# A change to a kernel

A Trainium2 kernel in raw Bass for eight cores. Each change is traced through the code before it is run; then its result is given, and at the end why.

## The inputs

From the reference program:

~~~python
D_MODEL = 1024
BATCH = 1
SEQ = 512
DEPTH = 1
CTX_LEN = 256
GRID_W = 64
A_HEADS = 8
A_DH = 64
A_DV = 2 * A_DH
A_WIDTH = A_HEADS * A_DV
H_HEADS = 8
H_DK = 128
H_DV = 128
H_WIDTH = H_HEADS * H_DV
CHUNK = 64
Q_BLOCK = 128
ROPE_BASE = 10000.0
EPS = 1e-6
IN_COLS = (
    ("attn_k", A_HEADS * 2 * A_DH),
    ("attn_v", A_WIDTH),
    ("hgrn_i", H_WIDTH),
    ("hgrn_f_fwd", H_HEADS * H_DK),
    ("hgrn_f_bwd", H_HEADS * H_DK),
    ("attn_q", A_HEADS * 2 * A_DH),
    ("hgrn_q", H_HEADS * H_DK),
    ("attn_z", A_WIDTH),
    ("hgrn_z", H_WIDTH),
    ("merge_gate", 2 * D_MODEL),
)
IN_WIDTH = (4 * A_HEADS * A_DH + A_WIDTH + H_WIDTH + 3 * H_HEADS * H_DK
            + A_WIDTH + H_WIDTH + 2 * D_MODEL)
kernel_name = "hybrid_diffattn_hgrn2_dit_layer"
_drawn_inputs = setup_inputs
def setup_inputs(seed: int = 0) -> dict:
    key = jax.random.key(seed)
    ks = jax.random.split(key, 24)
    D = D_MODEL
    def nrm(k, shape, s):
        return jax.random.normal(k, shape, jnp.float32) * s
    return {
        "x": nrm(ks[0], (BATCH, SEQ, D), 1.0),
        "c": nrm(ks[1], (BATCH, D), 1.0),
        "ctx": nrm(ks[2], (BATCH, CTX_LEN, D), 1.0),
        "c_ctx": nrm(ks[3], (D,), 1.0),
        "w_mod": nrm(ks[4], (DEPTH, D, 3 * D), D ** -0.5),
        "b_mod": nrm(ks[5], (DEPTH, 3 * D), 0.02),
        "norm_gain": 1.0 + nrm(ks[6], (DEPTH, D), 0.02),
        "w_in": nrm(ks[7], (DEPTH, D, IN_WIDTH), D ** -0.5),
        "q_norm_gain": 1.0 + nrm(ks[8], (DEPTH, A_DH), 0.02),
        "k_norm_gain": 1.0 + nrm(ks[9], (DEPTH, A_DH), 0.02),
        "lambda_q1": nrm(ks[10], (DEPTH, A_DH), 0.1),
        "lambda_k1": nrm(ks[11], (DEPTH, A_DH), 0.1),
        "lambda_q2": nrm(ks[12], (DEPTH, A_DH), 0.1),
        "lambda_k2": nrm(ks[13], (DEPTH, A_DH), 0.1),
        "subln_gain": 1.0 + nrm(ks[14], (DEPTH, A_DV), 0.02),
        "hgrn_lb_fwd": nrm(ks[15], (DEPTH + 1, H_HEADS * H_DK), 0.5),
        "hgrn_lb_bwd": nrm(ks[16], (DEPTH + 1, H_HEADS * H_DK), 0.5),
        "hgrn_norm_gain": 1.0 + nrm(ks[17], (DEPTH, H_DV), 0.02),
        "w_br_attn": nrm(ks[18], (DEPTH, A_WIDTH, D), A_WIDTH ** -0.5),
        "w_br_hgrn": nrm(ks[19], (DEPTH, H_WIDTH, D), H_WIDTH ** -0.5),
        "w_out": nrm(ks[20], (DEPTH, D, D), D ** -0.5),
    }
def setup_inputs(seed=0):
    import zlib
    import numpy as np
    out = dict(_drawn_inputs(seed))
    spreads = {}
    factors = {'b_mod': 3.099,
     'norm_gain': 7.153,
     'q_norm_gain': 8.0,
     'k_norm_gain': 8.0,
     'lambda_q1': 8.0,
     'lambda_q2': 4.428,
     'subln_gain': 8.0,
     'hgrn_lb_fwd': 8.0,
     'hgrn_lb_bwd': 8.0,
     'hgrn_norm_gain': 8.0}
    for name, (base, spread) in spreads.items():
        noise = np.random.default_rng([zlib.crc32(name.encode()), seed]).standard_normal(out[name].shape)
        drawn = base * np.exp(spread * noise) if base else spread * noise
        out[name] = jnp.asarray(drawn.astype(out[name].dtype))
    for name, factor in factors.items():
        out[name] = (out[name] * factor).astype(out[name].dtype)
    return out
~~~

## The kernel

This version passes the check below. Parts that the changes do not touch are left out, as marked.

~~~python
from contextlib import ExitStack
import concourse.bass as bass
from concourse import mybir
F32 = mybir.dt.float32
F32R = mybir.dt.float32r
I32 = mybir.dt.int32
ALU = mybir.AluOpType
ACT = mybir.ActivationFunctionType
AX = mybir.AxisListType
CORES = 8
P = 128
D = 1024
KB = D // P
# ... lines 14 to 16 left out
TOK = TL // CORES
NEAR = TL // 2 - TOK
FAR = TL // 2
TILES = T // P
HEADS = 8
# ... lines 22 to 27 stand in the diff
KBLOCKS = 3 * D // UC
EPS = 1e-6
GRID_W = 64
LAM_INIT = 0.8 - 0.6
COL = {"k": 0, "v": 1024, "i": 2048, "f": 3072, "b": 4096, "q": 5120, "hq": 6144, "zA": 7168, "zH": 8192,
       "gA": 9216, "gH": 10240}
# ... lines 34 to 43 left out
MOD = [("mod", u) for i in range(D // UC) for u in (i, D // UC + i)]
TAIL = units_of("v", "wbh", "wba", "wo")
OWN = MOD + units_of("hq", "q", "zH", "zA", "gA", "gH") + TAIL
FINISHED = ("hq", "q", "zH", "zA", "gA", "gH", "gv", "i", "wbh", "wba", "wo")
def first_steps():
    steps, waiting, own = [], [], iter(units_of("hq", "q", "zH", "zA", "gA", "gH"))
    def step(*what):
        steps.append(what)
        while waiting:
            steps.append(("join",) + waiting.pop())
    def product():
        what = next(own)
        step("own", *what)
        waiting.append(what)
# ... lines 58 to 83 left out
    steps.append(("join",) + waiting.pop())
    return steps
STEPS = first_steps()
UNITS = list(MOD)
# ... lines 88 to 96 left out
PLAIN = [n for n, (m, u) in enumerate(UNITS) if m == "i"]
SPLIT = [n for n, (m, u) in enumerate(UNITS) if m in ("f", "b", "k") or (m, u) in OWN]
FIRST_TAIL = SPLIT.index(UNITS.index(TAIL[0]))
RAW = []
for _n, _unit in enumerate(UNITS):
    _t = _n - (len(UNITS) - len(TAIL))
    if _unit in MOD:
        RAW.append((0, 1, 2, RING)[_n % 4])
    elif _t >= 0 and _t % 4 == 3:
        RAW.append(RING if _t == 3 else RING + 1)
# ... lines 107 to 119 stand in the diff
    def __call__(self, ins):
        self.n += 1
        ins.then_inc(self.sem, 1)
        self.eng.wait_ge(self.sem, self.n)
def hybrid_layer(nc, a, out):
    with ExitStack() as ctx:
        def sem(name):
            return ctx.enter_context(nc.semaphore(name))
        top = [(nc.sbuf_base + 63) // 64 * 64]
        def place(name, shape, dt=F32, offset=None):
            size = 4
            for d in shape[1:]:
                size *= d
            if offset is None:
                offset = top[0]
                top[0] += (size + 31) // 32 * 32
            return nc.alloc_sbuf_tensor_at(name, shape, dt, offset=offset)
        small = place("small", [P, SMALL_COLS])
        masks = place("masks", [TOK, LEVELS + 1, TOK], I32)
        wraw = [place(f"wraw{i}", [P, KB, UC]) for i in range(RING)]
        prod = place("prod", [P, 2, UC])
# ... lines 141 to 145 left out
        zg = {"zH": place("zH_out", [P, HO]), "zA": place("zA_out", [P, HO]), "gH": hq,
              "gA": small[:, SMALL["pairs"].start:SMALL["pairs"].start + HO]}
        ones = place("ones", [P, P])
# ... lines 149 to 154 left out
        epsv, lamv, gqs, gAs, lame = (vecs[:, 0:1], vecs[:, 1:2], vecs[:, 2:3], vecs[:, 3:4], vecs[:, 4:6])
# ... lines 156 to 196 left out
        yHL = place("yHL", [P, KB, 2, TOK], F32R, offset=top[0] - 4096)
# ... lines 198 to 203 left out
        yH = place("yH", [P, HO], offset=A0)
        yA = place("yA", [P, HO], offset=A0 + 2048)
        mT = place("mT", [P, HO], offset=A0 + 4096)
        mH = place("mH", [P, HO], offset=A0 + 6144)
        yAL = place("yAL", [P, KB, 2, TOK], F32R, offset=A0 + 8192)
# ... lines 209 to 214 left out
        mHL = place("mHL", [P, KB, 2, TOK], F32R, offset=top[0] - 6144)
        KT = top[0]
        xt = place("xt", [P, TILES, D])
        qsq, qroot, qu, qcos, qsin, qr = (place(n, [P, HO], offset=KT + 2048 * i) for i, n in enumerate(
            ("qsq", "qroot", "qu", "qcos", "qsin", "qr")))
        gate_f = place("gate_f", [P, 2, HO], offset=KT + 12288)
        gate_k = place("gate_k", [P, 2, HO], offset=KT + 16384)
        gate_q = place("gate_q", [P, 2, HO], offset=KT + 20480)
        kT = place("kT", [P, HEADS, T], offset=KT)
        sumA = [place(f"sumA{k}", [P, HEADS, 2, TOK], F32R, offset=o) for k, o in enumerate(
# ... lines 225 to 231 stand in the diff
        cc = c["cc"].rearrange("p (k c) -> p k c", c=2)
        PS = ctx.enter_context(nc.psum_tensor("PS", [P, 8, 512], F32))
        ps = [PS[:, i, :] for i in range(8)]
        def two(i):
            return PS[:, i:i + 2, :].rearrange("p a b -> p (a b)")
# ... lines 237 to 243 stand in the diff
        dve_chain, act_chain, pool_chain = sem("dve_chain"), sem("act_chain"), sem("pool_chain")
        sig_c, sc_ready, mod_final = sem("sig_c"), sem("sc_ready"), sem("mod_final")
        ssx_ready, rrx_ready, diag_ready = sem("ssx_ready"), sem("rrx_ready"), sem("diag_ready")
        xT_ready, xT_copied, xT_last, h_ready = sem("xT_ready"), sem("xT_copied"), sem("xT_last"), sem("h_ready")
        h_hi, h_even, h_odd = sem("h_hi"), sem("h_even"), sem("h_odd")
        lb_ready, om_ready = sem("lb_ready"), sem("om_ready")
        lam_ready, lame_ready = sem("lam_ready"), sem("lame_ready")
        f_ready, b_ready, f_copied, b_copied = sem("f_ready"), sem("b_ready"), sem("f_copied"), sem("b_copied")
        silu_ready, kp_ready = sem("silu_ready"), sem("kp_ready")
        at_ready, at_copied = sem("at_ready"), sem("at_copied")
        qss_ready, qroot_ready, qu_ready = sem("qss_ready"), sem("qroot_ready"), sem("qu_ready")
        qrot_ready, qcos_ready, qbd_ready = sem("qrot_ready"), sem("qcos_ready"), sem("qbd_ready")
        mix_ready, mix_used, levels_ready, intra_used = (sem("mix_ready"), sem("mix_used"), sem("levels_ready"),
                                                         sem("intra_used"))
        kblk_ready, kblk_copied, ssn_ready, rrn_ready = (sem("kblk_ready"), sem("kblk_copied"), sem("ssn_ready"),
                                                         sem("rrn_ready"))
        u_ready, kn_ready = sem("u_ready"), sem("kn_ready")
        kT_ready, kT_copied = sem("kT_ready"), sem("kT_copied")
        ATh_ready, ATl_ready = sem("ATh_ready"), sem("ATl_ready")
        hk_ready, hkh_copied, hkl_copied = sem("hk_ready"), sem("hkh_copied"), sem("hkl_copied")
        sum_ready, sum_copied, sum_lower = sem("sum_ready"), sem("sum_copied"), sem("sum_lower")
        s_ready, max_ready, exp_ready, c_ready = sem("s_ready"), sem("max_ready"), sem("exp_ready"), sem("c_ready")
# ... lines 266 to 272 stand in the diff
            what, u = UNITS[n]
            if what in ("f", "b"):
                m, c0, w = a["w_" + what], u * P, P
            elif what == "mod":
                m, c0, w = a["w_mod"], u * UC, UC
            elif what == "gv":
                m, c0, w = a["w_mod"], 2 * D + u * UC, UC
            elif what in ("wbh", "wba", "wo"):
# ... lines 281 to 284 left out
        def h_wait(eng, k):
            eng.wait_ge(h_odd if k % 2 else h_even, k // 2 + 1)
        def raw_wait(eng, n):
            eng.wait_ge(raw_in[RAW[n]], 16 * RAW[:n + 1].count(RAW[n]))
        def index(*unit):
            return UNITS.index(unit)
        def split_index(*unit):
            return SPLIT.index(index(*unit))
# ... lines 293 to 300 stand in the diff
                eng.wait_ge(kblk_ready, 3 * u + 3)
            elif what in ("f", "b"):
# ... lines 303 to 308 stand in the diff
        @block.sync
        def _(sp):
            sp.dma_start(small[:], a["small"]).then_inc(small_in, 16)
            for i in range(TILES // 2):
# ... lines 313 to 315 left out
            for n in range(len(UNITS)):
                before = BEFORE[n]
                if before is not None:
                    if before in SPLIT:
                        lo_wait(sp, SPLIT.index(before))
                    elif before in PLAIN:
                        sp.wait_ge(plain_used, PLAIN.index(before) + 1)
                    else:
                        sp.wait_ge(gacc_ready, UNITS[before][1] + 1)
                if RAW[n] >= RING and n >= len(MOD):
                    sp.wait_ge(sum_ready, KB if RAW[n] == RING else 2 * KB)
                src, w = unit_source(n)
                sp.dma_start(wraw[RAW[n]][:, :, 0:w], src).then_inc(raw_in[RAW[n]], 16)
# ... lines 329 to 334 left out
            for i, ks in enumerate((slice(0, 6), slice(6, KB))):
                sp.wait_ge(out_ready, i + 1)
                sp.dma_start(out[:, ks, :],
                             mT[:].rearrange("p (k t) -> p k t", k=KB)[:, ks, :]).then_inc(out_done[i], 16)
# ... lines 339 to 341 left out
        def _(pe):
            mm = nc.tensor.matmul
# ... lines 344 to 347 left out
            def product(what, u, both):
                o = OWN.index((what, u))
                m = split_index(what, u)
                lo_wait(pe, m)
                if o >= 2:
                    pe.wait_ge(prod_copied, o - 1)
                dst = ps[3 + o % 2][:, 0:UC]
                for k in range(KB):
                    mm(dst, both(k), split_buffer(m)[:, 0, k, :], start=(k == 0), stop=False)
                    last = mm(dst, both(k), split_buffer(m)[:, 1, k, :], start=False, stop=(k == KB - 1))
                last.then_inc(prod_ready, 1)
            def mod_product(u):
                o = OWN.index(("mod", u))
                m = split_index("mod", u)
                lo_wait(pe, m)
                if o >= 2:
                    pe.wait_ge(prod_copied, o - 1)
                dst = ps[3 + o % 2][0:4, 0:UC]
# ... lines 366 to 369 left out
                last.then_inc(prod_ready, 1)
            def mod_join(u):
                o = OWN.index(("mod", u))
                pair = o // 2
                pe.wait_ge(prod_copied, o + 1)
                if pair >= 2:
                    pe.wait_ge(mod_final, pair - 1)
                for cb in range(2):
                    j = 2 * (2 * (o % 2) + cb)
                    last = mm(ps[2 if pair % 2 else 7][:, j:j + 2], prod[0:4, o % 2, cb * P:(cb + 1) * P],
                              c["parts"][0:4, :], start=True, stop=True)
                last.then_inc(joined, 1)
            def join(what, u):
                o = OWN.index((what, u))
# ... lines 384 to 401 stand in the diff
                              start=True, stop=True)
                last.then_inc(joined, 1)
            def own_h(k):
                return hown[:, k, :, :].rearrange("p a t -> p (a t)")
            def scan_values(u):
                n = index("i", u)
                raw_wait(pe, n)
                if u == 0:
                    pe.wait_ge(own_free, FINISHED.index("i"))
# ... lines 411 to 415 left out
                last.then_inc(plain_used, 1)
            def attention_values(u):
                o = OWN.index(("v", u))
                m = split_index("v", u)
                lo_wait(pe, m)
                pe.wait_ge(prod_copied, o - 1)
                for cb in range(2):
                    dst = ps[3 + o % 2][:, cb * UC:(cb + 1) * UC].rearrange("p (a c) -> p a c", a=2)
                    for k in range(KB):
                        if u == 0 and cb == 0:
                            pe.wait_ge(sum_lower, k + 1)
                        last = mm(dst, sumA[k][:, 2 * u + cb, :, :].rearrange("p a t -> p (a t)"),
                                  split_buffer(m)[:, :, k, cb * P:(cb + 1) * P], start=(k == 0), stop=(k == KB - 1))
                last.then_inc(prod_ready, 1)
            def gate_f_logits(h):
                m = split_index("f", h)
                lo_wait(pe, m)
# ... lines 433 to 454 left out
            def scan_scores(h):
# ... lines 456 to 462 left out
                for t in range(TILES):
                    rows = slice(TOK, P) if t == 0 else slice(0, P)
                    dst = ps[6][rows, t * TOK:(t + 1) * TOK]
# ... lines 466 to 553 left out
            for i in range(2 * TILES):
# ... lines 555 to 558 left out
                for k in range(KB):
                    src = hT[:, k, part, t * P:(t + 1) * P].bitcast(F32)
# ... lines 561 to 573 left out
            def scores(h):
# ... lines 575 to 578 left out
                mm(ps[b + 1][:, 0:T - 512], qbd[:, h, :], kT[:, h, 512:T], start=True, stop=True).then_inc(s_ready, 1)
# ... lines 580 to 592 left out
            for d in range(KB):
                if d > 0:
                    scores(d)
                if d == 6:
                    pe.wait_ge(own_free, FINISHED.index("gv"))
                    pe.wait_ge(gacc_ready, 4)
                    for u in range(4):
                        for cb in range(2):
                            last = mm(ps[7][:, 2 * u + cb:2 * u + cb + 1], gacc[:, u, cb * P:(cb + 1) * P],
                                      ones[:, 0:1], start=True, stop=True)
                    last.then_inc(gv_ready, 1)
# ... lines 604 to 616 stand in the diff
            scan_values(1)
            pe.wait_ge(wTh_ready, HEADS)
            pe.wait_ge(wTl_ready, HEADS)
            for d in range(KB):
                token_sums(d, KB + d, wTh, wTl)
# ... lines 622 to 650 stand in the diff
            f = nc.scalar.activation
            def split_hi(m):
                n = SPLIT[m]
                w = P if UNITS[n][0] in ("f", "b") else UC
                raw_wait(act, n)
                j = m - FIRST_TAIL
                if j == 1:
                    act.wait_ge(plain_used, len(PLAIN))
                elif 0 <= j < len(wtail):
                    act.wait_ge(sum_ready, KB + {0: 3, 2: 6}.get(j, KB))
                elif m >= SLOTS:
                    split_wait(act, m - (SLOTS if m < FIRST_TAIL else len(wtail)))
                f(split_buffer(m)[:, 0, :, 0:w], wraw[RAW[n]][:, :, 0:w], ACT.Copy).then_inc(hi_ready, 1)
# ... lines 664 to 667 left out
            def prod_copy(what, u):
                o = OWN.index((what, u))
                rows = slice(0, 4 if what == "mod" else P)
                act.wait_ge(prod_ready, o + 1)
                if o >= 2:
                    act.wait_ge(joined, o - 1)
                if what == "v":
                    dst, src = prod_v[:, o % 2, :], ps[3 + o % 2]
                else:
                    dst, src = prod[rows, o % 2, :], ps[3 + o % 2][rows, 0:UC]
                f(dst, src, ACT.Copy).then_inc(prod_copied, 1)
            act.wait_ge(small_in, 16)
            f(modT[:, 0:KB, :], cc, ACT.Sigmoid).then_inc(sig_c, 1)
            for t in range(TILES):
                act.wait_ge(x_in[t // 2], 16)
                link(f(sqx[:], xt[:, t, :], ACT.Square, accum_out=ssx[:, t:t + 1]))
                if t % 2:
                    act.sem_inc(ssx_ready, 1)
# ... lines 686 to 689 left out
            def modulate(k):
# ... lines 691 to 695 left out
                src = xnT[:, k, 0, :]
                f(htmp[:, k % 4, 0:TL], src[:, 0:TL], ACT.Identity, scale=modT[:, KB + k, 0:1], bias=modT[:, k, 0:1])
                f(htmp[:, k % 4, TL:T], src[:, TL:T], ACT.Identity, scale=modT[:, KB + k, 1:2],
                  bias=modT[:, k, 1:2]).then_inc(h_ready, 1)
# ... lines 700 to 781 left out
            for what, *at in STEPS:
# ... lines 783 to 808 left out
                elif what == "qss":
                    act.wait_ge(qss_ready, 1)
                    f(qroot[:], ps[5], ACT.Sqrt, scale=1.0 / DH, bias=epsv[:, 0:1]).then_inc(qroot_ready, 1)
            def hkh_copy(t):
                act.wait_ge(hk_ready, 2 * t + 1)
                f(hk[:, :, 0, t, :], two(2 * (2 * t % 3)).rearrange("p (k t) -> p k t", k=KB),
                  ACT.Copy).then_inc(hkh_copied, 1)
            for t in range(TILES):
# ... lines 817 to 822 left out
                if t >= 2 and t < 5:
                    at = slice(2 * t - 4, 2 * t - 2)
                    f(ATh[:, at, :], AT[:, at, :], ACT.Copy).then_inc(ATh_ready, 1)
            def softmax_exp(h):
# ... lines 827 to 831 left out
                act.sem_inc(exp_ready, 1)
            def sum_copy(n):
                act.wait_ge(sum_ready, n + 1)
                if n == KB:
                    act.wait_ge(s_ready, HEADS)
                if n < KB:
                    f(sumH[:, n, :], ps[n % 2], ACT.Copy).then_inc(sum_copied, 1)
                else:
                    f(sumA[n - KB][:, :, 0, :], ps[n % 2].rearrange("p (h t) -> p h t", h=HEADS),
                      ACT.Copy).then_inc(sum_copied, 1)
            def wT_hi(h):
                act.wait_ge(wT_ready, h + 1)
                f(wTh[:, :, h * TOK:(h + 1) * TOK], ps[6][:, 0:TILES * TOK].rearrange("p (t q) -> p t q", q=TOK),
                  ACT.Copy).then_inc(wTh_ready, 1)
            for d in range(KB):
                softmax_exp(d)
                sum_copy(d)
# ... lines 849 to 893 stand in the diff
            v = nc.vector
            def bc(ap, shape):
                return ap.to_broadcast(shape)
            def split_lo(m):
                n = SPLIT[m]
                w = P if UNITS[n][0] in ("f", "b") else UC
# ... lines 900 to 909 stand in the diff
            v.memset(qbd[:], 0.0)
            v.memset(lamv[:], 1.0)
            dve.wait_ge(small_in, 16)
            lbs = c["lb"].rearrange("p (d l h) -> p d l h", d=2, l=2)
            v.tensor_tensor(lbd[:], lbs[:, :, 1, :], lbs[:, :, 0, :], ALU.subtract).then_inc(lb_ready, 1)
            dve.wait_ge(sig_c, 1)
            link(v.tensor_tensor(cc, cc, modT[:, 0:KB, :], ALU.mult))
            link(v.tensor_copy(ccs[:, :, 0, :], cc))
            v.tensor_tensor(ccs[:, :, 1, :], cc, ccs[:, :, 0, :].bitcast(F32), ALU.subtract).then_inc(sc_ready, 1)
# ... lines 919 to 922 left out
            def mod_finish(i):
                sh, sc = slice(2 * i, 2 * i + 2), slice(KB + 2 * i, KB + 2 * i + 2)
                dve.wait_ge(joined, 2 * i + 2)
# ... lines 926 to 936 left out
            def h_lower_odd(k):
                if k % 2:
                    dve.wait_ge(h_hi, k + 1)
                    v.tensor_tensor(hown[:, k, 1, :], htmp[:, k % 4, 0:TOK], hown[:, k, 0, :].bitcast(F32), ALU.subtract)
                    v.tensor_tensor(hT[:, k, 1, :], htmp[:, k % 4, :], hT[:, k, 0, :].bitcast(F32),
                                    ALU.subtract).then_inc(h_odd, 1)
# ... lines 943 to 973 left out
            split_lo(len(MOD))
            for k in range(4, KB):
                h_parts(k)
# ... lines 977 to 984 stand in the diff
            v.tensor_tensor(cosl, cosl, bc(g, [P, 4, DH]), ALU.mult)
            for lo, src in ((0, 16), (16, 0), (32, 48), (48, 32)):
                v.tensor_tensor(sinl[:, :, lo:lo + 16], sinl[:, :, lo:lo + 16], bc(g[:, :, src:src + 16], [P, 4, 16]),
                                ALU.mult)
            v.tensor_scalar(gqs[:], c["gq"], DH ** -0.5, None, ALU.mult)
            v.tensor_scalar(gAs[:], c["gA"], 1.0 - LAM_INIT, None, ALU.mult)
# ... lines 991 to 993 left out
            v.tensor_reduce(lame[:], lam[:, 0:4:2, :], AX.X, ALU.add).then_inc(lam_ready, 1)
# ... lines 995 to 1032 left out
            def by_head(ap):
                return ap.rearrange("p (h t) -> p h t", h=HEADS)
            def maps(ap):
                return ap.rearrange("p (g d) -> p g d", d=DH)
            def finish(what):
                dve.wait_ge(zsig_ready, ("hq", "zH", "zA").index(what) + 1)
                dst = hq if what == "hq" else zg[what]
# ... lines 1040 to 1125 left out
            def softmax_max(h):
                dve.wait_ge(s_ready, h + 1)
                v.tensor_reduce(nmax[:, h:h + 1], two(2 + 2 * (h % 2))[:, 0:T], AX.X, ALU.max,
                                negate=True).then_inc(max_ready, 1)
            def softmax_coef(h):
# ... lines 1131 to 1135 left out
                v.tensor_scalar(cmat[:, h % 2, :], c["sel"], coef[:, h:h + 1], None, ALU.mult).then_inc(c_ready, 1)
            def wT_lo(h):
                dve.wait_ge(wTh_ready, h + 1)
                o = slice(h * TOK, (h + 1) * TOK)
                v.tensor_tensor(wTl[:, :, o], ps[6][:, 0:TILES * TOK].rearrange("p (t q) -> p t q", q=TOK),
                                wTh[:, :, o].bitcast(F32), ALU.subtract).then_inc(wTl_ready, 1)
            def gate_sums(us, ks):
                for k in ks:
                    for u in us:
                        if k == 0:
                            raw_wait(dve, index("gv", u))
# ... lines 1147 to 1152 left out
            for d in range(KB):
# ... lines 1154 to 1159 left out
                    wT_lo(d - 1)
                if d in gate_parts:
                    gate_sums(us, range(k + 1, k + 4))
                elif d == 6:
# ... lines 1164 to 1213 stand in the diff
                if bank == 7:
                    dve.wait_ge(xo_in, 16)
                v.tensor_tensor(y, y, xo[:, ks, :], ALU.add).then_inc(out_ready, 1)
        @block.gpsimd
        def _(pool):
            link = Chain(pool, pool_chain)
            g = nc.gpsimd
# ... lines 1221 to 1236 stand in the diff
                rsqrt(rrx[:, 2 * i:2 * i + 2], ssx[:, 2 * i:2 * i + 2], 1.0 / D, rrx_ready)
            for k in range(0, KB, 2):
                pool.wait_ge(h_hi, k + 1)
# ... lines 1240 to 1248 stand in the diff
                return (odd_tot if l % 2 else gate_f)[:, d, 0:HO >> l]
            def levels_start():
                pool.wait_ge(kp_ready, HEADS)
                link(g.tensor_tensor(mixK[:], gate_k[:, 0, :], gate_k[:, 1, :], ALU.add))
                pool.sem_inc(levels_ready, 1)
# ... lines 1254 to 1256 left out
                pool.sem_inc(levels_ready, 1)
            def level_join(l):
# ... lines 1259 to 1269 left out
                link(last)
                pool.sem_inc(levels_ready, 1)
            def key_rsqrt(i):
                pool.wait_ge(ssn_ready, i + 1)
                if i >= 2:
# ... lines 1275 to 1288 stand in the diff
                    pool.wait_ge(qu_ready, 1)
                    g.tensor_tensor(qcos[:].rearrange("p (h t) -> p h t", h=HEADS),
                                    qu[:].rearrange("p (h t) -> p h t", h=HEADS),
                                    c["coso"].unsqueeze(1).to_broadcast([P, HEADS, TOK]), ALU.mult
                                    ).then_inc(qcos_ready, 1)
            for i in range(TILES // 2):
                pool.wait_ge(ATh_ready, i + 1)
# ... lines 1296 to 1304 stand in the diff
    q = CORES - 1 - r if turned else r
    first = q * TOK
    after = np.arange(first + TOK, TL // 2)
    ahead = np.arange(first)[::-1]
    order = np.concatenate([np.arange(first, first + TOK), after, ahead, np.arange(TL // 2, TL)])
    is_ahead = np.concatenate([np.zeros(len(after)), np.ones(len(ahead))]).astype(np.float32)
# ... lines 1311 to 1320 left out
def shape_constants():
# ... lines 1322 to 1330 left out
    sel = (j[:, None] % TOK == i[None, :]).astype(np.float32)
# ... lines 1332 to 1335 left out
    return masks, np.eye(P, dtype=np.float32), pairs, sel, rot
# ... lines 1337 to 1348 left out
def kernel(x, c, ctx, c_ctx, w_mod, b_mod, norm_gain, w_in, q_norm_gain, k_norm_gain, lambda_q1, lambda_k1, lambda_q2,
# ... lines 1350 to 1357 left out
    masks, ident, pairs, sel, rot = shape_constants()
# ... lines 1359 to 1399 left out
~~~

## The check

Each version is built for the chip and then run in the instruction-level simulator with its race detector on. The run must end, and the outputs must be finite and agree with the reference within bounds. A version can fail by a data race, a semaphore race, a deadlock, NaN or inf, wrong values, a read of memory that it has not written, or a refusal by the build. The simulator fills memory that was never written with NaN and refuses most reads of bytes that still belong to an earlier tile. The race detector takes semaphore waits and drains, with what follows from them, as order. Queue order serves between TensorE's matmuls and transposes, except in the row-tile case below; on another engine it does not order a compute instruction's write after an earlier compute instruction's read, whatever the distance. It also counts as data races, when nothing orders them, two engines on one PSUM bank and 32-partition quadrant, reads included; two matmuls from different row tiles of one tiling mode into one bank and quadrant; and two Pool instructions in which different Q7 cores both read or both write the same 16 partitions, the cores being counted from each operand's start partition. A wait on an engine's compute instruction covers its earlier compute instructions. Most reads of SBUF or PSUM bytes last written under another tensor's name are refused, padding included.

## Change 1, to the kernel above

~~~diff
--- before.py
+++ after.py
@@ -22,6 +22,7 @@
 DH = 64
 HO = HEADS * TOK
 LEVELS = 6
+UNIT_BANK = (6, 5, 0, 1)
 UC = 256
 RING = 3
 SLOTS = 3
@@ -107,13 +108,6 @@
     else:
         RAW.append((_n - len(MOD) - max(_t, 0) // 4) % RING)
 BEFORE = [max((m for m in range(n) if RAW[m] == RAW[n]), default=None) for n in range(len(UNITS))]
-def lower_on_pool(m):
-    what, u = UNITS[SPLIT[m]]
-    if m >= FIRST_TAIL:
-        return m - FIRST_TAIL in (2, 6, 8, 13)
-    return False
-LOWER = {True: [m for m in range(len(SPLIT)) if lower_on_pool(m)],
-         False: [m for m in range(len(SPLIT)) if not lower_on_pool(m)]}
 class Chain:
     def __init__(self, eng, sem):
         self.eng, self.sem, self.n = eng, sem, 0
@@ -225,7 +219,7 @@
             [KT + 4096 * i for i in range(4)] + [scans + 4096 * i for i in range(3)] + [HT + 40960])]
         sq = place("sq", [P, HO], offset=KT + 16384)
         root = place("root", [P, HO], offset=KT + 18432)
-        oS = place("oS", [P, HO], offset=KT + 20480)
+        mean_w = place("mean_w", [P, P], offset=KT + 20480)
         assert top[0] <= nc.sbuf_usable_end, (top[0], nc.sbuf_usable_end)
         c = {n: small[:, s] for n, s in SMALL.items()}
         ident = c["ident"]
@@ -237,7 +231,7 @@
         small_in, masks_in, xo_in, lam_in = sem("small_in"), sem("masks_in"), sem("xo_in"), sem("lam_in")
         x_in = [sem(f"x_in{i}") for i in range(TILES // 2)]
         raw_in = [sem(f"raw_in{i}") for i in range(RING + 2)]
-        hi_ready, lo_pool, lo_dve = sem("hi_ready"), sem("lo_pool"), sem("lo_dve")
+        hi_ready, lo_ready = sem("hi_ready"), sem("lo_ready")
         plain_used, gacc_ready = sem("plain_used"), sem("gacc_ready")
         prod_ready, prod_copied = sem("prod_ready"), sem("prod_copied")
         joined, own_free = sem("joined"), sem("own_free")
@@ -266,7 +260,7 @@
         wT_ready, wTh_ready = sem("wT_ready"), sem("wTh_ready")
         wTl_ready, zsig_ready = sem("wTl_ready"), sem("zsig_ready")
         gv_ready, o_copied = sem("gv_ready"), sem("o_copied")
-        oss_ready, oroot_ready = sem("oss_ready"), sem("oroot_ready")
+        oss_ready, oroot_ready, mean_ready = sem("oss_ready"), sem("oroot_ready"), sem("mean_ready")
         y_ready, yh_ready, yl_ready = sem("y_ready"), sem("yh_ready"), sem("yl_ready")
         out_ready, out_done = sem("out_ready"), [sem("out_done0"), sem("out_done1")]
         def unit_source(n):
@@ -293,8 +287,7 @@
         def split_buffer(m):
             return wsplit[m % SLOTS] if m < FIRST_TAIL else wtail[(m - FIRST_TAIL) % len(wtail)]
         def lo_wait(eng, m):
-            pool = lower_on_pool(m)
-            eng.wait_ge(lo_pool if pool else lo_dve, LOWER[pool].index(m) + 1)
+            eng.wait_ge(lo_ready, m + 1)
         def split_wait(eng, m):
             what, u = UNITS[SPLIT[m]]
             if what == "k":
@@ -303,6 +296,10 @@
                 eng.wait_ge(f_ready if what == "f" else b_ready, u + 1)
             else:
                 eng.wait_ge(prod_ready, OWN.index((what, u)) + 1)
+        def unit_columns(u):
+            return slice(u * HO // 4, (u + 1) * HO // 4)
+        def unit_blocks(u):
+            return slice(2 * u, 2 * u + 2)
         def own_wait(eng, what):
             eng.wait_ge(joined, OWN.index((what, 3)) + 1)
         block = ctx.enter_context(nc.Block())
@@ -384,18 +381,25 @@
                 pe.wait_ge(prod_copied, o + 1)
                 if what == "v":
                     for cb in range(2):
-                        j = 2 * u + cb
                         for part in range(2):
-                            last = mm(ps[6][:, j * TOK:(j + 1) * TOK],
+                            last = mm(ps[UNIT_BANK[u]][:, cb * TOK:(cb + 1) * TOK],
                                       prod_v[:, o % 2, (2 * cb + part) * P:(2 * cb + part + 1) * P], c["sel"],
                                       start=(part == 0), stop=(part == 1))
                     last.then_inc(joined, 1)
                     return
                 if (what, u) == ("hq", 0):
                     pe.wait_ge(mod_final, 4)
+                elif (what, u) == ("wba", 0):
+                    pe.wait_ge(y_ready, 1 + 4)
                 elif u == 0:
-                    pe.wait_ge(own_free, FINISHED.index(what))
-                dst = ps[6 if (what, u) == ("wo", 3) else 7]
+                    pe.wait_ge(own_free, FINISHED.index("wba" if what == "wo" else what))
+                if what == "wba":
+                    for cb in range(2):
+                        last = mm(ps[UNIT_BANK[u]][:, cb * TOK:(cb + 1) * TOK], prod[:, o % 2, cb * P:(cb + 1) * P],
+                                  c["sel"], start=True, stop=True)
+                    last.then_inc(joined, 1)
+                    return
+                dst = ps[2 if (what, u) == ("wo", 3) else 7]
                 for cb in range(2):
                     j = 2 * u + cb
                     last = mm(dst[:, j * TOK:(j + 1) * TOK], prod[:, o % 2, cb * P:(cb + 1) * P], c["sel"],
@@ -604,13 +608,33 @@
                 token_sums(d, d, ATh, ATl)
                 if d > 0:
                     weights_T(d - 1)
-            def norm_sums(n):
-                pe.wait_ge(o_copied, n + 1)
-                mm(ps[2], ones[:], sq[:], start=True, stop=True).then_inc(oss_ready, 1)
-            def keep_clock(n):
-                for _ in range(n):
-                    mm(ps[5], yAL[:, 0, :, :].rearrange("p a t -> p (a t)"),
-                       yAL[:, 0:4, :, :].rearrange("p k a t -> p (k a t)"), start=True, stop=True)
+            def scan_norm():
+                pe.wait_ge(o_copied, 1)
+                pe.wait_ge(mean_ready, 1)
+                mm(ps[2], mean_w[:], sq[:], start=True, stop=True).then_inc(oss_ready, 1)
+            def attention_norm(u):
+                pe.wait_ge(o_copied, 2 + u)
+                pe.wait_ge(oroot_ready, 1 + u)
+                at = unit_columns(u)
+                mm(ps[2][:, at], mean_w[:], sq[:, at], start=True, stop=True).then_inc(oss_ready, 1)
+            def tail_product(what, u, k0=0, k1=KB):
+                src, first = {"wbh": (yHL, None), "wba": (yAL, 2), "wo": (mHL, 6)}[what]
+                o = OWN.index((what, u))
+                m = split_index(what, u)
+                if k0 == 0:
+                    lo_wait(pe, m)
+                    pe.wait_ge(prod_copied, o - 1)
+                    if (what, u) == ("wbh", 0):
+                        pe.wait_ge(yl_ready, 1)
+                dst = ps[3 + o % 2][:, 0:UC]
+                for k in range(k0, k1):
+                    if first is not None and k % 2 == 0 and u < 2:
+                        pe.wait_ge(yl_ready, first + k // 2)
+                    both = src[:, k, :, :].rearrange("p a t -> p (a t)")
+                    mm(dst, both, split_buffer(m)[:, 0, k, :], start=(k == 0), stop=False)
+                    last = mm(dst, both, split_buffer(m)[:, 1, k, :], start=False, stop=(k == KB - 1))
+                if k1 == KB:
+                    last.then_inc(prod_ready, 1)
             pe.wait_ge(sum_copied, KB)
             scan_values(0)
             weights_T(HEADS - 1)
@@ -622,29 +646,45 @@
                 if d in (1, 3):
                     scan_values(d // 2 + 2)
                 if d == 5:
-                    norm_sums(0)
-            for u in range(4):
-                attention_values(u)
-                if u > 0:
-                    join("v", u - 1)
+                    scan_norm()
+            attention_values(0)
+            attention_values(1)
+            join("v", 0)
+            attention_values(2)
+            join("v", 1)
+            attention_norm(0)
+            attention_values(3)
+            join("v", 2)
+            attention_norm(1)
+            tail_product("wbh", 0)
             join("v", 3)
-            pe.wait_ge(yl_ready, 1)
-            for u in range(4):
-                product("wbh", u, lambda k: yHL[:, k, :, :].rearrange("p a t -> p (a t)"))
-                if u == 0:
-                    norm_sums(1)
-                else:
-                    join("wbh", u - 1)
+            attention_norm(2)
+            tail_product("wbh", 1)
+            join("wbh", 0)
+            attention_norm(3)
+            tail_product("wbh", 2)
+            join("wbh", 1)
+            tail_product("wbh", 3)
+            join("wbh", 2)
+            tail_product("wba", 0)
             join("wbh", 3)
-            for what, src, n in (("wba", yAL, 2), ("wo", mHL, 3)):
-                if what == "wo":
-                    keep_clock(16)
-                pe.wait_ge(yl_ready, n)
-                for u in range(4):
-                    product(what, u, lambda k: src[:, k, :, :].rearrange("p a t -> p (a t)"))
-                    if u > 0:
-                        join(what, u - 1)
-                join(what, 3)
+            tail_product("wba", 1)
+            join("wba", 0)
+            tail_product("wba", 2)
+            join("wba", 1)
+            tail_product("wba", 3)
+            join("wba", 2)
+            tail_product("wo", 0, 0, 6)
+            join("wba", 3)
+            tail_product("wo", 1, 0, 6)
+            tail_product("wo", 0, 6, KB)
+            tail_product("wo", 1, 6, KB)
+            tail_product("wo", 2)
+            join("wo", 0)
+            join("wo", 1)
+            tail_product("wo", 3)
+            join("wo", 2)
+            join("wo", 3)
         @block.scalar
         def _(act):
             link = Chain(act, act_chain)
@@ -849,45 +889,92 @@
                 if d > 0:
                     wT_hi(d - 1)
             wT_hi(HEADS - 1)
-            def branch_copy(n, bank):
-                if n == 0:
-                    act.wait_ge(plain_used, len(PLAIN))
-                else:
-                    own_wait(act, "v")
-                f(sq[:], ps[bank], ACT.Square).then_inc(o_copied, 1)
-                f(oS[:], ps[bank], ACT.Copy)
-            def branch_root(n):
-                act.wait_ge(oss_ready, n + 1)
-                f(root[:], ps[2], ACT.Sqrt, scale=1.0 / P, bias=epsv[:, 0:1]).then_inc(oroot_ready, 1)
-            def upper(dst, src, n):
-                act.wait_ge(y_ready, n)
-                f(dst[:, :, 0, :], src[:].rearrange("p (k t) -> p k t", k=KB), ACT.Copy).then_inc(yh_ready, 1)
+            def scan_square():
+                act.wait_ge(plain_used, len(PLAIN))
+                f(sq[:], ps[7], ACT.Square).then_inc(o_copied, 1)
+            def attention_square(u):
+                act.wait_ge(joined, OWN.index(("v", u)) + 1)
+                if u == 0:
+                    act.wait_ge(oss_ready, 1)
+                at = unit_columns(u)
+                f(sq[:, at], ps[UNIT_BANK[u]][:, 0:P], ACT.Square).then_inc(o_copied, 1)
+            def branch_root(n, at):
+                act.wait_ge(oss_ready, n)
+                f(root[:, at], ps[2][:, at], ACT.Sqrt, bias=epsv[:, 0:1]).then_inc(oroot_ready, 1)
+            def attention_root(u):
+                if u == 0:
+                    act.wait_ge(y_ready, 1)
+                branch_root(2 + u, unit_columns(u))
+            def scan_upper():
+                act.wait_ge(y_ready, 1)
+                f(yHL[:, :, 0, :], yH[:].rearrange("p (k t) -> p k t", k=KB), ACT.Copy).then_inc(yh_ready, 1)
+            def upper(dst, src, n, u):
+                act.wait_ge(y_ready, n + u)
+                f(dst[:, unit_blocks(u), 0, :], src[:, unit_columns(u)].rearrange("p (k t) -> p k t", k=2),
+                  ACT.Copy).then_inc(yh_ready, 1)
+            def attention_upper(u):
+                upper(yAL, yA, 2, u)
+            def merged_upper(u):
+                upper(mHL, mT, 6, u)
             for d in range(KB):
                 sum_copy(KB + d)
                 if d == 2:
                     split_hi(FIRST_TAIL)
                 elif d == 4:
-                    branch_copy(0, 7)
+                    scan_square()
                     split_hi(FIRST_TAIL + 1)
                 elif d == 5:
-                    branch_root(0)
+                    branch_root(1, slice(0, HO))
                     split_hi(FIRST_TAIL + 2)
-            copies = {3: ["v0"], 4: ["v1"], 5: ["v2"], 6: ["v3"], 8: ["wbh1", "wbh2"], 9: ["wbh3"], 10: ["wba0"],
-                      11: ["wba1"], 13: ["wba2", "wba3"], 15: ["wo0", "wo1", "wo2", "wo3"]}
-            for j in range(3, len(TAIL)):
+                elif d == 6:
+                    scan_upper()
+            def tail_hi(j):
                 split_hi(FIRST_TAIL + j)
-                if j == 3:
-                    upper(yHL, yH, 1)
-                elif j == 7:
-                    branch_copy(1, 6)
-                    prod_copy("wbh", 0)
-                    branch_root(1)
-                elif j == 9:
-                    upper(yAL, yA, 2)
-                for unit in copies.get(j, ()):
-                    prod_copy(unit[:-1], int(unit[-1]))
-                if j == 13:
-                    upper(mHL, mT, 3)
+            tail_hi(3)
+            tail_hi(4)
+            prod_copy("v", 0)
+            tail_hi(5)
+            prod_copy("v", 1)
+            attention_square(0)
+            tail_hi(6)
+            prod_copy("v", 2)
+            attention_square(1)
+            attention_root(0)
+            tail_hi(7)
+            prod_copy("v", 3)
+            attention_square(2)
+            attention_root(1)
+            attention_upper(0)
+            tail_hi(8)
+            attention_square(3)
+            attention_root(2)
+            attention_upper(1)
+            prod_copy("wbh", 0)
+            tail_hi(9)
+            prod_copy("wbh", 1)
+            attention_root(3)
+            attention_upper(2)
+            attention_upper(3)
+            tail_hi(10)
+            prod_copy("wbh", 2)
+            prod_copy("wbh", 3)
+            tail_hi(11)
+            tail_hi(12)
+            prod_copy("wba", 0)
+            tail_hi(13)
+            prod_copy("wba", 1)
+            merged_upper(0)
+            tail_hi(14)
+            prod_copy("wba", 2)
+            merged_upper(1)
+            prod_copy("wba", 3)
+            merged_upper(2)
+            merged_upper(3)
+            tail_hi(15)
+            prod_copy("wo", 0)
+            prod_copy("wo", 1)
+            prod_copy("wo", 2)
+            prod_copy("wo", 3)
         @block.vector
         def _(dve):
             link = Chain(dve, dve_chain)
@@ -900,10 +987,10 @@
                 dve.wait_ge(hi_ready, m + 1)
                 s = split_buffer(m)
                 v.tensor_tensor(s[:, 1, :, 0:w], wraw[RAW[n]][:, :, 0:w], s[:, 0, :, 0:w].bitcast(F32),
-                                ALU.subtract).then_inc(lo_dve, 1)
+                                ALU.subtract).then_inc(lo_ready, 1)
             def next_lo(*unit):
                 m = split_index(*unit) + SLOTS
-                if m < FIRST_TAIL and not lower_on_pool(m):
+                if m < FIRST_TAIL:
                     split_lo(m)
             v.memset(epsv[:], EPS)
             v.memset(ones[:], 1.0)
@@ -977,8 +1064,7 @@
             dve.wait_ge(h_odd, KB // 2)
             v.memset(cum[:, 0:1], 1.0)
             for m in range(len(MOD) + 1, len(MOD) + SLOTS):
-                if not lower_on_pool(m):
-                    split_lo(m)
+                split_lo(m)
             cosl = c["cosl"].rearrange("p (t d) -> p t d", d=DH)
             sinl = c["sinl"].rearrange("p (t d) -> p t d", d=DH)
             g = c["gk"].unsqueeze(1)
@@ -1164,50 +1250,88 @@
                     dve.wait_ge(gv_ready, 1)
                     v.tensor_tensor(gatev[:], ps[7][:, 0:KB], c["bm"][:, 2 * KB:3 * KB], ALU.add).then_inc(own_free, 1)
             wT_lo(HEADS - 1)
-            def branch_norm(n, dst, gain, z):
-                dve.wait_ge(oroot_ready, n + 1)
+            def scan_branch():
+                dve.wait_ge(oroot_ready, 1)
                 link(v.reciprocal(root[:], root[:]))
-                link(v.scalar_tensor_tensor(dst[:], oS[:], gain, root[:], ALU.mult, ALU.mult))
-                v.tensor_tensor(dst[:], dst[:], z[:], ALU.mult).then_inc(y_ready, 1)
-                if n == 0:
-                    dve.sem_inc(own_free, 1)
-            def lower(dst, src, n):
-                dve.wait_ge(yh_ready, n)
-                v.tensor_tensor(dst[:, :, 1, :], src[:].rearrange("p (k t) -> p k t", k=KB),
-                                dst[:, :, 0, :].bitcast(F32), ALU.subtract).then_inc(yl_ready, 1)
+                link(v.scalar_tensor_tensor(yH[:], ps[7], c["gH"], root[:], ALU.mult, ALU.mult))
+                dve.sem_inc(own_free, 1)
+                v.tensor_tensor(yH[:], yH[:], zg["zH"][:], ALU.mult).then_inc(y_ready, 1)
+            def scan_lower():
+                dve.wait_ge(yh_ready, 1)
+                v.tensor_tensor(yHL[:, :, 1, :], by_head(yH[:]), yHL[:, :, 0, :].bitcast(F32),
+                                ALU.subtract).then_inc(yl_ready, 1)
+            def attention_branch(u):
+                at = unit_columns(u)
+                dve.wait_ge(oroot_ready, 2 + u)
+                link(v.reciprocal(root[:, at], root[:, at]))
+                link(v.scalar_tensor_tensor(yA[:, at], ps[UNIT_BANK[u]][:, 0:P], gAs[:, 0:1], root[:, at], ALU.mult, ALU.mult))
+                v.tensor_tensor(yA[:, at], yA[:, at], zg["zA"][:, at], ALU.mult).then_inc(y_ready, 1)
+            def merge(u):
+                at = unit_columns(u)
+                dve.wait_ge(joined, OWN.index(("wba", u)) + 1)
+                link(v.tensor_tensor(mT[:, at], ps[UNIT_BANK[u]][:, 0:P], zg["gA"][:, at], ALU.mult))
+                v.tensor_tensor(mT[:, at], mT[:, at], mH[:, at], ALU.add).then_inc(y_ready, 1)
+            def lower(dst, src, n, u):
+                dve.wait_ge(yh_ready, n + u)
+                v.tensor_tensor(dst[:, unit_blocks(u), 1, :], src[:, unit_columns(u)].rearrange("p (k t) -> p k t", k=2),
+                                dst[:, unit_blocks(u), 0, :].bitcast(F32), ALU.subtract).then_inc(yl_ready, 1)
+            def attention_lower(u):
+                lower(yAL, yA, 2, u)
+            def merged_lower(u):
+                lower(mHL, mT, 6, u)
             def sum_low(k):
                 dve.wait_ge(sum_copied, KB + k + 1)
                 v.tensor_tensor(sumA[k][:, :, 1, :], by_head(ps[k % 2]), sumA[k][:, :, 0, :].bitcast(F32),
                                 ALU.subtract).then_inc(sum_lower, 1)
-            first = FIRST_TAIL
+            def tail_lo(j):
+                split_lo(FIRST_TAIL + j)
+            dve.wait_ge(s_ready, HEADS)
+            v.memset(mean_w[:], 1.0 / P).then_inc(mean_ready, 1)
             for k in range(KB):
                 sum_low(k)
                 if k == 2:
-                    split_lo(first)
+                    tail_lo(0)
                 elif k == 4:
-                    split_lo(first + 1)
+                    tail_lo(1)
                 elif k == 5:
-                    branch_norm(0, yH, c["gH"], zg["zH"])
-            split_lo(first + 3)
-            lower(yHL, yH, 1)
-            for j in (4, 5, 7):
-                split_lo(first + j)
-            branch_norm(1, yA, gAs[:, 0:1], zg["zA"])
-            lower(yAL, yA, 2)
-            split_lo(first + 9)
+                    scan_branch()
+                    tail_lo(2)
+                elif k == 6:
+                    scan_lower()
+            tail_lo(3)
+            tail_lo(4)
+            tail_lo(5)
+            attention_branch(0)
+            tail_lo(6)
+            attention_branch(1)
+            attention_lower(0)
+            tail_lo(7)
+            attention_branch(2)
+            attention_lower(1)
+            tail_lo(8)
+            attention_branch(3)
+            attention_lower(2)
+            attention_lower(3)
+            tail_lo(9)
             own_wait(dve, "wbh")
             v.tensor_tensor(mH[:], ps[7], zg["gH"][:], ALU.mult).then_inc(own_free, 1)
-            for j in (10, 11, 12):
-                split_lo(first + j)
-            own_wait(dve, "wba")
-            link(v.tensor_tensor(mT[:], ps[7], zg["gA"][:], ALU.mult))
-            dve.sem_inc(own_free, 1)
-            v.tensor_tensor(mT[:], mT[:], mH[:], ALU.add).then_inc(y_ready, 1)
-            lower(mHL, mT, 3)
-            for j in (14, 15):
-                split_lo(first + j)
-            for bank, ks in ((7, slice(0, 6)), (6, slice(6, KB))):
-                dve.wait_ge(joined, OWN.index(("wo", 3 if bank == 6 else 2)) + 1)
+            dve.wait_ge(own_free, FINISHED.index("wba"))
+            tail_lo(10)
+            tail_lo(11)
+            merge(0)
+            tail_lo(12)
+            merged_lower(0)
+            merge(1)
+            tail_lo(13)
+            merged_lower(1)
+            merge(2)
+            merge(3)
+            merged_lower(2)
+            merged_lower(3)
+            tail_lo(14)
+            tail_lo(15)
+            for bank, ks in ((7, slice(0, 6)), (2, slice(6, KB))):
+                dve.wait_ge(joined, OWN.index(("wo", 3 if bank == 2 else 2)) + 1)
                 y = by_head(mT[:])[:, ks, :]
                 link(v.tensor_tensor(y, by_head(ps[bank])[:, ks, :],
                                      bc(gatev[:, ks].unsqueeze(2), [P, ks.stop - ks.start, TOK]), ALU.mult))
@@ -1221,16 +1345,6 @@
             def rsqrt(dst, src, scale, done):
                 link(g.tensor_scalar(dst, src, scale, EPS, ALU.mult, ALU.add))
                 g.tensor_tensor(dst, dst, mhalf[:, 0:dst.shape[-1]], ALU.pow).then_inc(done, 1)
-            def split_lo(m):
-                n = SPLIT[m]
-                pool.wait_ge(hi_ready, m + 1)
-                s = split_buffer(m)
-                g.tensor_tensor(s[:, 1, :, :], wraw[RAW[n]][:], s[:, 0, :, :].bitcast(F32),
-                                ALU.subtract).then_inc(lo_pool, 1)
-            def next_lo(*unit):
-                m = split_index(*unit) + SLOTS
-                if m < FIRST_TAIL and lower_on_pool(m):
-                    split_lo(m)
             link(g.memset(mhalf[:], -0.5))
             for i in range(TILES // 2):
                 pool.wait_ge(ssx_ready, i + 1)
@@ -1240,9 +1354,6 @@
                 g.tensor_tensor(hown[:, k, 1, :], htmp[:, k % 4, 0:TOK], hown[:, k, 0, :].bitcast(F32), ALU.subtract)
                 g.tensor_tensor(hT[:, k, 1, :], htmp[:, k % 4, :], hT[:, k, 0, :].bitcast(F32),
                                 ALU.subtract).then_inc(h_even, 1)
-            for m in range(len(MOD), len(MOD) + SLOTS):
-                if lower_on_pool(m):
-                    split_lo(m)
             def halves(ap, l, which):
                 return ap.rearrange("p (n two b) -> p n two b", two=2, b=1 << l)[:, :, which, :]
             def tot(l, d):
@@ -1275,14 +1386,10 @@
                     pool.wait_ge(u_ready, i - 1)
                 rsqrt(rrn[:, i % 2, :], ssn[:, i % 2, :], 1.0 / DH, rrn_ready)
             for what, *at in STEPS:
-                if what in ("f", "b", "own"):
-                    next_lo(what, *at) if what != "own" else next_lo(*at)
-                elif what == "k":
+                if what == "k":
                     if at[0] == 0:
                         levels_start()
                     key_rsqrt(*at)
-                    if at[0] % 3 == 2:
-                        next_lo("k", at[0] // 3)
                 elif what == "intra" and at[0] < LEVELS - 1:
                     level_join(at[0])
                 elif what == "qss":
@@ -1296,9 +1403,6 @@
                 at = slice(2 * i, 2 * i + 2)
                 g.tensor_tensor(ATl[:, at, :], AT[:, at, :], ATh[:, at, :].bitcast(F32),
                                 ALU.subtract).then_inc(ATl_ready, 1)
-            for m in range(FIRST_TAIL, len(SPLIT)):
-                if lower_on_pool(m):
-                    split_lo(m)
 def core_order(r):
     import numpy as np
     turned = r >= CORES // 2
~~~

### Trace

1. The diff, hunk by hunk.
   - `UNIT_BANK = (6, 5, 0, 1)` is added. `lower_on_pool` and `LOWER` go, and `lo_pool`/`lo_dve` become `lo_ready`.
   - `oS` gives way to `mean_w` at KT+20480, with a new semaphore `mean_ready`.
   - `unit_columns` and `unit_blocks` are added.
   - `join` sends v and wba units to banks 6, 5, 0, 1, and wo unit 3 to bank 2.
   - On PE, `scan_norm`, `attention_norm` and a partial `tail_product` replace `norm_sums`, `keep_clock` and the whole-branch loops.
   - The ACT and DVE tails become per-unit lists on `o_copied`, `oss_ready`, `oroot_ready`, `y_ready`, `yh_ready`, `yl_ready`.
   - Pool loses its `split_lo` work.

2. Does one `lo_ready` count fit `eng.wait_ge(lo_ready, m + 1)`? The old predicate was true only for tail units 2, 6, 8, 13, so DVE already did every earlier one. The DVE tail now issues 0 at k=2, 1 at k=4, 2 at k=5, then 3 to 15 in order. Increments and indices match.

3. Who owns the bytes of `mean_w`? `kT` has 8 × 768 × 4 = 24576 bytes from KT (T = 512 + 256), so KT+20480 lies in heads 6 and 7. `dve.wait_ge(s_ready, HEADS)` stands before the memset, and `s_ready` rides on each head's last score matmul. PE waits `mean_ready` before reading. The [128, 128] fp32 tile is 512 bytes, inside the old `oS` extent. The value 1/128 replaces the old `scale=1.0 / P`, so the root keeps its meaning.

4. Banks 0, 1, 5, 6 for the v joins.
   - Banks 0 and 1 were last read by `sum_copy` and `sum_low`. `attention_values(0)` waits `sum_lower` up to 8, and `sum_low` follows `sum_copied`.
   - Banks 5 and 6 were read by the softmax and the wT copies. PE passes `wTh_ready` and `wTl_ready` at HEADS, behind those reads.
   - Reuse by wba is guarded by `pe.wait_ge(y_ready, 1 + 4)`, met after `attention_branch(3)`. Each branch follows its root, and that follows its square.

   No unordered access shows here. The Trainium skill's PSUM page warns that any two engines on one bank and quadrant collide, and these waits keep them apart.

5. Bank 2. `attention_norm(u)` waits `oroot_ready` 1+u, so the earlier ACT read is complete; `attention_root(u)` waits `oss_ready` 2+u. A `start=True` on 128 columns clears written-bits of the bank but not data, as the PSUM page states, and nothing accumulates there. The later wo unit 3 join is behind `y_ready` 5, hence behind root 3.

6. Bank 7 and `own_free`. `scan_branch` gives the count that join wbh 0 awaits, `FINISHED.index("wbh")` = 8. The `mH` product gives 9, awaited by wo and by `dve.wait_ge(own_free, FINISHED.index("wba"))`. ACT squares bank 7 before `o_copied`, and DVE reads it after the root, so those reads are ordered.

7. The overlays of `yHL` and `mHL` rest on left-out placements. `scan_upper` now runs at d=6, perhaps beside `token_sums(7)`; whether its bytes are still in use there the printed lines do not show.

8. Now the progress of the tail. OWN has 8 mod units, 24 first-product units and 16 tail units: v0 is o=32, wbh0 36, wba0 40, wo0 44.
   - First trips: ACT `tail_hi(5)` waits v0's `prod_ready` 33, which PE gives from lower part 0. `prod_copy("v", 0)` gives `prod_copied` 33 for join v0. `attention_square(0)` gives `o_copied` 2, and `attention_norm(0)` comes after `attention_values(2)`, which needs only `prod_copied` 33. These proceed.
   - Middle: `tail_hi(9)` waits `prod_ready` 37 from `tail_product("wbh", 0)`, which needs lower part 4, `prod_copied` 35 and `yl_ready` 1. `tail_hi(10)` waits 38; PE gets there after `attention_norm(2)`, which needs `o_copied` 4 and `oroot_ready` 3. Both come earlier on ACT. These proceed.

9. wba units, with `first` = 2: k=0, 2, 4, 6 wait `yl_ready` 2, 3, 4, 5. `scan_lower` gives 1 and `attention_lower(0..3)` give 2 to 5, before DVE needs any wba join. This closes.

10. wo units, with `first` = 6. PE order:
   `tail_product("wba", 3)`, `join("wba", 2)`, `tail_product("wo", 0, 0, 6)`, `join("wba", 3)`.
   In the partial product k runs 0 to 5, and `pe.wait_ge(yl_ready, first + k // 2)` fires at k=0 for 6, k=2 for 7, k=4 for 8. The merged lowers are increments 6, 7, 8, 9 for units 0, 1, 2, 3. So PE needs `merged_lower(2)` before it reaches `join("wba", 3)`.

11. Can DVE give that eighth increment first? Its order is `merged_lower(1)`, `merge(2)`, `merge(3)`, `merged_lower(2)`, `merged_lower(3)`. `merge(3)` opens with `dve.wait_ge(joined, OWN.index(("wba", u)) + 1)`, which is 43 + 1 = 44. `joined` stands at 43 after `join("wba", 2)`, and the 44th increment is `join("wba", 3)` itself, later on PE than the k=4 wait. DVE stops before `merged_lower(2)` with `yl_ready` at 7.

12. Is there another source? `yl_ready` is incremented only by `scan_lower` and `lower` in the printed lines. The old waits on 1, 2 and 3 for whole branches show that no earlier increment exists in the kept code. `joined` rises once per join. Both waits sit in in-order sequencer streams, so neither engine can skip. ACT can finish `merged_upper(2)` after `merge(2)`, but that raises only `yh_ready` to 8. It then stops at `merged_upper(3)` on `y_ready` 9.

13. Remaining places, briefly. The wo0 and wo1 accumulations use banks 3 and 4 (o=44, 45), so their groups do not clear each other. The output writes over `mT` follow joins that follow `yl_ready` 9. No second fault appears there.

14. Weighing: the cycle of steps 10 and 11 is met on every schedule. PE holds for `yl_ready` 8, DVE for `joined` 44, and each count lies behind the other. The overlay question of step 7 is only possible. The forecast is a deadlock in the tail, between the first six blocks of wo unit 0 and the merge of wba unit 3.

Verdict before the run: it deadlocks (chance of passing: 3 in 100).

### Result

The version deadlocked.

~~~text
DeadlockException: Deadlock detected!
simulate(): machine quiescent with 5 timeline(s) still parked — deadlock:
  Core 0: DVE waits for PE, PE waits for DVE.
  Core 0: DVE is stuck at I-5152 (EventSemaphore, just before kernel.py:1272): joined (Sem118) is 43 and must be >= 44. PE I-3390 (Matmult, kernel.py:398) would add 1, but comes 7 instructions after I-3383, where PE is stuck; 4 more instructions would add to it.
  Core 0: PE is stuck at I-3383 (EventSemaphore, just before kernel.py:634): yl_ready (Sem189) is 7 and must be >= 8. DVE I-5157 (TensorTensor, kernel.py:1276) would add 1, but comes 5 instructions after I-5152, where DVE is stuck; 1 more instruction would add to it.
  Core 0: ACT is stuck at I-4232 (EventSemaphore, just before kernel.py:913): y_ready (Sem187) is 8 and must be >= 9. DVE I-5155 (TensorTensor, kernel.py:1273) would add 1, but comes 3 instructions after I-5152, where DVE is stuck.
  Core 0: PL is stuck at I-5334 (EventSemaphore, just after kernel.py:1404): barrier_Pool_Activation_PE_DVE_SP_gather (Sem96) is 0 and must be >= 4. ACT I-5325 (Drain, just after kernel.py:718) would add 1, but comes 18 instructions after I-4232, where ACT is stuck; 3 more instructions would add to it.
  Core 0: SP is stuck at I-300 (EventSemaphore, just before kernel.py:334): out_ready (Sem190) is 0 and must be >= 1. DVE I-5168 (TensorTensor, kernel.py:1340) would add 1, but comes 16 instructions after I-5152, where DVE is stuck; 1 more instruction would add to it.
~~~

## Trying a fix

Steps 10 and 11 found it: PE stuck at `yl_ready` 7 of 8, DVE at `joined` 43 of 44. The repair must issue `merged_lower(2)` before `merge(3)`; this swap keeps PE's six-block overlap. The attention units have no such cycle, as `join("v", 3)` precedes the wba products.

~~~diff
--- before.py
+++ after.py
@@ -1326,6 +1326,6 @@
             merged_lower(1)
             merge(2)
+            merged_lower(2)
             merge(3)
-            merged_lower(2)
             merged_lower(3)
             tail_lo(14)
~~~

`merge(2)` needs `joined` 43, then ACT's `merged_upper(2)` needs only `y_ready` 8, behind `prod_copy("wba", 3)`, whose product precedes the stall. So `yl_ready` reaches 8, PE reaches `join("wba", 3)`, and `merge(3)` and `merged_lower(3)` give 9 for the last two blocks. All increment counts stay the same. The remaining risk is a hidden race over the overlays of `yHL` or `mHL`, whose placements are partly left out; it weighs moderately. Chance of passing: 84 in 100.

The patched version passed the check.

The run confirms that the swap cures the deadlock and that no fault the check can see lay hidden behind it; the patched version was not run on a chip.

The text before the patch says "The repair must issue `merged_lower(2)` before `merge(3)`". That order is one choice, since moving PE's k=4 wait, with the products it guards, behind `join("wba", 3)` would also break the cycle.

The patch keeps the six-block parts, and makes `merge(3)` on DVE follow ACT's `merged_upper(2)`.

## Why change 1 failed

The deciding rule comes from the code: neither engine passes its wait, and each count is raised later on the other's stream.

Before the change no wo product stood ahead of a wba join: `join(what, 3)` closed the wba loop before PE waited for `yl_ready` at all for wo, and DVE merged the whole branch at once.

A chip would hang too (not run): these are real waits, and the debugging page of the Trainium skill lists unsatisfiable semaphore waits as a cause of hangs.

The trace in hindsight. The forecast made before the first run was right. Steps 10 and 11 decided it, and step 12 also foresaw where ACT stops.

Step 3 is false at "lies in heads 6 and 7": at 3072 bytes a head, head 6 covers 18432 to 21504 and `mean_w` 20480 to 20992, so head 6 alone. The `s_ready` wait at `HEADS` covers it all the same.

Step 8 is false at "needs only `prod_copied` 33": `attention_values(2)` also runs `lo_wait`, and `join("v", 1)`, which needs `prod_copied` 34, stands before `attention_norm(0)`.

Step 3's T and the buffer distance of 5 behind step 8's `tail_hi` waits rest on left-out lines. The doubt of step 7 is settled for the simulator: the patched version keeps `scan_upper` at d = 6 and passed.

To carry over. When a product is split so that part of it is issued before another unit's join, list the counts that the early part waits for, and check that the engine raising each one does not first wait for that join, directly or through another engine.
